# A change to a kernel

A Trainium2 kernel in raw Bass. Each change is traced through the code before it is run; then its result is given, and at the end why.

## The inputs

From the reference program:

~~~python
D_MODEL = 1024
BATCH = 1
SEQ = 256
DEPTH = 1
CONV_DIM = 512
CONV_WIDTH = 31
GLA_HEADS = 4
GLA_DK = 128
GLA_DV = 256
GLA_LOWRANK = 16
GLA_TAU = 16.0
GLA_CHUNK = 64
QK_DIM = GLA_HEADS * GLA_DK
V_DIM = GLA_HEADS * GLA_DV
N_BRANCH = 2
N_GROUPS = 4
EXPERTS_PER_GROUP = 8
N_EXPERTS = N_GROUPS * EXPERTS_PER_GROUP
TOP_K = 2
D_EXPERT = 512
EPS = 1e-6
N_MOD = 6
IN_SIZES = (2 * CONV_DIM, QK_DIM, QK_DIM, V_DIM, V_DIM, GLA_LOWRANK, N_BRANCH * D_MODEL)
IN_DIM = 2 * CONV_DIM + 2 * QK_DIM + 2 * V_DIM + GLA_LOWRANK + N_BRANCH * D_MODEL
ATTN_GROUPS = ((128, 1), (512, 4), (2048, 16))
N_ATTN_GROUPS = len(ATTN_GROUPS)
HEADS_PER_GROUP = 6
ATTN_HEADS = N_ATTN_GROUPS * HEADS_PER_GROUP
HEAD_DIM = 64
ATTN_WIDTH = ATTN_HEADS * HEAD_DIM
ATTN_OUT_WIDTH = HEADS_PER_GROUP * HEAD_DIM
REL_BUCKETS = 32
REL_MAX_DISTANCE = 2048
POOL_WINDOWS = (2, 4, 8, 16)
POOL_WIDTH = D_MODEL
POOL_GROUP = POOL_WIDTH // len(POOL_WINDOWS)
SSD_INNER = D_MODEL
SSD_HEAD_DIM = 64
def setup_inputs(seed=0):
    out = dict(first_inputs(seed))
    for name, value in second_inputs(seed + 1).items():
        if name != "x":
            out[name + "_2"] = value
    return out
def setup_inputs(seed=0):
    import zlib
    import numpy as np
    out = dict(_drawn_inputs(seed))
    spreads = {}
    factors = {'g_norm1': 3.339,
     'b_dw': 8.0,
     'g_conv_ln': 6.402,
     'b_conv_ln': 8.0,
     'b_conv_pw': 8.0,
     'b_a2': 8.0,
     'g_gla_norm': 6.684,
     'g_norm2': 2.878,
     'b_router_g': 8.0,
     'b_router_e': 8.0,
     'rel_bias_2': 7.733,
     'ln1_g_2': 3.582,
     'b_gate_2': 8.0,
     'ssd_conv_b_2': 4.74,
     'ssd_norm_w_2': 6.52,
     'ln2_g_2': 4.694,
     'ffn_conv_b_2': 4.837,
     'final_g_2': 25.873,
     'ssd_d_2': 49.206}
    for name, (base, spread) in spreads.items():
        noise = np.random.default_rng([zlib.crc32(name.encode()), seed]).standard_normal(out[name].shape)
        drawn = base * np.exp(spread * noise) if base else spread * noise
        out[name] = __import__('jax').numpy.asarray(drawn.astype(out[name].dtype))
    for name, factor in factors.items():
        out[name] = (out[name] * factor).astype(out[name].dtype)
    return out
~~~

## The kernel

This version passes the check below. Parts that the changes do not touch are left out, as marked.

~~~python
from contextlib import ExitStack
import concourse.bass as bass
from concourse import mybir
import numpy as np
F32 = mybir.dt.float32
F32R = mybir.dt.float32r
U32 = mybir.dt.uint32
ALU = mybir.AluOpType
ACT = mybir.ActivationFunctionType
AX = mybir.AxisListType.X
P = 128
S = 256
D = 1024
KT = D // P
NE = 32
NS = 3
SLOT = 2048
NU = 4
UNIT = 1024
WIDE = 4096
LEVELS = (32, 16, 8, 4, 2, 1)
WINDOWS = (2, 4, 8, 16)
IN1 = dict(a=0, gt=512, q=1024, k=1536, v=2048, r=3072, a1=4096, gates=4112)
IN2 = dict(q=0, k=1152, v=2304, pool=3456, z=4480, xbc=5504, dt=7040, gates=7056)
COLS = [("g_norm1", 8), ("g_norm2", 8), ("g_final", 8), ("c", 8), ("b_ada", 48), ("b_ada_f", 16),
        ("w_dw", 124), ("b_dw", 4), ("g_conv_ln", 4), ("b_conv_ln", 4), ("b_conv_pw", 8), ("g_gla_norm", 8),
        ("ln1_g_2", 8), ("b_gate_2", 24), ("pool_scale_2", 8), ("ssd_conv_w_2", 48), ("ssd_conv_b_2", 12),
        ("ssd_d_2", 8), ("ssd_norm_w_2", 8), ("ln2_g_2", 8), ("ffn_conv_w_2", 132), ("ffn_conv_b_2", 44),
        ("final_g_2", 8), ("router_b", 1), ("dt_bias", 16), ("a_log", 16), ("eps", 1), ("rtab", 18), ("w_a2", 512),
        ("w_a1", 128), ("w_dt", 128), ("w_r", 288)]
CONSTS = [("ident", 128), ("ones", 128), ("sel", 6), ("u128", 128), ("before", 128), ("invcnt", 4 * 256), ("iota", 64), ("down4", 4)]
CONSTS1 = [("u64", 128), ("masks", 7 * 128), ("oh", 3 * 384)]
CAP = 32
def spans(table):
    at, out = 0, {}
    for name, n in table:
        out[name] = (at, n)
        at += n
    return out, at
COL_AT, NCOLS = spans(COLS)
CONST_AT, NCONST = spans(CONSTS + CONSTS1)
NCONST0 = spans(CONSTS)[1]
CONSTS_FIRST = CONST_AT["u128"][0]
COLS_FIRST = COL_AT["w_a2"][0]
NCONST1 = spans(CONSTS1[:2])[1]
def constants():
    c = np.zeros((P, NCONST), np.float32)
    def put(name, v):
        at, n = CONST_AT[name]
        c[:v.shape[0], at:at + n] = v
    i = np.arange(P)
    put("ident", np.eye(P))
    put("ones", np.ones((P, P)))
    le = i[:, None] <= i[None, :]
    same = i[:, None] // 64 == i[None, :] // 64
    put("u64", (le & same) / 16.0)
    put("u128", le * 1.0)
    ms = []
    for m in LEVELS:
        blk = i[:, None] // (2 * m) == i[None, :] // (2 * m)
        ms.append(blk & (i[:, None] % (2 * m) < m) & (i[None, :] % (2 * m) >= m))
    ms.append(i[:, None] == i[None, :])
    put("masks", np.concatenate(ms, 1) * 1.0)
    t = np.arange(S) + 1
    put("invcnt", np.broadcast_to(np.concatenate([1.0 / np.minimum(t, w) for w in WINDOWS]), (P, 4 * S)))
    dist = 255 - np.arange(384)
    nf = np.maximum(dist, 1).astype(np.float32)
    large = 16 + (np.log(nf / np.float32(16)) / np.float32(np.log(2048 / 16)) * np.float32(16)).astype(np.int32)
    bucket = np.where(dist < 16, np.maximum(dist, 0), np.minimum(large, 31))
    oh = np.zeros((33, 3, 384))
    for g, (w, dil) in enumerate(((128, 1), (512, 4), (2048, 16))):
        ok = (dist >= 0) & (dist <= w) & (dist % dil == 0)
        oh[bucket[ok], g, np.arange(384)[ok]] = 1.0
        oh[32, g, ~ok] = -1e30
# ... lines 75 to 81 stand in the diff
    def __init__(self, name):
        self.name, self.sem, self.at, self.count = name, None, {}, 0
    def up(self, label=None, by=1):
        self.count += by
        self.at[label] = self.count
        return self.sem, by
    def __getitem__(self, label):
        return self.sem, self.at.get(label, 1)
    def now(self):
        return self.sem, self.count
class Blank:
    def skip(self, *a, **k):
        return self
    matmul = transpose = activation = tensor_tensor = tensor_scalar = scalar_tensor_tensor = skip
    tensor_copy = reciprocal = memset = dma_start = wait_ge = then_inc = reduce_max = reduce_sum = skip
    copy_predicated = max = max_index = alloc_register = reg_load = If_ne = skip
    def __enter__(self):
        return self
    def __exit__(self, *a):
        return None
class Piece:
    def __init__(self, n, name, i, width):
        self.n, self.name, self.i, self.width = n, name, i, width
        self.slot = None
def build(nc, T, out, scratch):
    ctx = ExitStack()
    with ctx:
        signals = []
        def signal(name):
            signals.append(Signal(name))
            return signals[-1]
        ARENA = 40870
        FINE = 12288
        arena = ctx.enter_context(nc.sbuf_tensor("arena", [P, ARENA], F32))
        with nc.sbuf_tensor("fine1", [P, FINE], F32R) as fine1:
            pass
        with nc.sbuf_tensor("above", [P, FINE], F32) as above:
            pass
        fine2 = ctx.enter_context(nc.sbuf_tensor("fine2", [P, FINE], F32R))
        idxb = ctx.enter_context(nc.sbuf_tensor("idxb", [P, 17], U32))
        banks = [ctx.enter_context(nc.psum_tensor(f"bank{i}", [P, 512], F32)) for i in range(8)]
        def shaped(v, *shape):
            names = "abcd"[:len(shape)]
            return v.rearrange(f"p ({' '.join(names)}) -> p {' '.join(names)}", **dict(zip(names, shape)))
        def flat(v):
            names = "abcd"[:len(v.shape) - 1]
            return v.rearrange(f"p {' '.join(names)} -> p ({' '.join(names)})")
        top = [0]
        def buf(n, *shape, at=None):
            if at is None:
                at = top[0]
                top[0] += n
            assert at + n <= ARENA, (at, n)
            v = arena[:, at:at + n]
            return shaped(v, *shape) if shape else v
        def repeat(v, n):
            return v.rearrange("p (o m) -> p o m", o=1).to_broadcast([P, n, v.shape[1]])
        def spread(v, n):
            return v.rearrange("p (m o) -> p m o", o=1).to_broadcast([P, v.shape[1], n])
        ring = [buf(SLOT) for _ in range(NS)]
        xbase = top[0]
        xT = buf(2048, 2, 1024)
        consts = buf(NCONST0)
        cols = buf(NCOLS)
        def col(name, i=0, n=1):
            at = COL_AT[name][0] + i
            return cols[:, at:at + n]
        h = buf(2048, 8, 256)
        u = buf(2048, 8, 256)
        mod = buf(64)
        am = buf(24)
        bias_row = buf(36)
        rstd_of = buf(2)
        perm = buf(16, 2, 8)
        aacc_at = top[0]
        aacc = buf(1024, 2, 512)
        base = top[0]
        sq = shaped(flat(xT), 8, 256)
        consts1_at = top[0]
        consts1 = buf(NCONST1)
# ... lines 162 to 204 left out
        ident, ones, u128, before = (const(n) for n in ("ident", "ones", "u128", "before"))
        invcnt = shaped(const("invcnt"), 4, 256)
        iota = const("iota")
# ... lines 208 to 223 left out
        rank = buf(64, 2, 32)
        slotn = buf(64, 2, 32)
        combO = buf(64, 2, 32)
        cnt = buf(2)
        uT_at = top[0]
        uT = buf(2048, 2, 1024)
        hot = buf(2 * 32 * CAP, 2, 32, CAP)
# ... lines 231 to 271 left out
        py = shaped(flat(p0)[:, 0:2048], 8, 256)
# ... lines 273 to 378 left out
        route, gathered, hid_v, expert_v, general_v, moe_h = (signal(n) for n in (
# ... lines 380 to 438 left out
        def tensor_program(e):
# ... lines 440 to 616 left out
            for li in range(7):
# ... lines 618 to 635 left out
                if li == 4:
                    ada_sums(10)
                    bank = misc(route, "bias")
# ... lines 639 to 716 left out
            bank = misc(route, "bias row")
            e.wait_ge(*route["bias"])
# ... lines 719 to 732 left out
            raw = misc(route, "columns")
# ... lines 734 to 745 left out
            e.wait_ge(*route["wr"])
# ... lines 747 to 763 left out
            bank = take(1, route, "count")
            spin(4, bank)
            e.wait_ge(*route["mask"])
# ... lines 767 to 779 left out
            e.wait_ge(*route["hot", 0])
# ... lines 781 to 783 left out
            for quad in range(8):
                i = quad % 2
                if quad == 4:
                    e.wait_ge(*route["flag"])
                    reg = e.alloc_register()
                    e.reg_load(reg, idxb[0:1, 16:17])
                for wn in range(2):
                    bank = take(wn, (silu_a, hid_v)[wn], quad)
                    for th in range(2):
                        slots = []
                        for pair in range(2):
                            s, slot, n = wide_of(quad, 4 * wn + 2 * th + pair)
                            e.wait_ge(*wide_in[s][n])
                            slots.append(slot)
                        if wn == 0:
                            if quad == 0 and th == 1:
                                gather_tokens(0, (1,))
                            e.wait_ge(*gathered[quad, th, 0])
                        for k in range(4):
                            if wn == 0 and k:
                                e.wait_ge(*gathered[(quad, th, k) if k < 3 else (quad, th)])
                            for x in range(4):
                                ins = e.matmul(bank[32 * x:32 * x + 32, :], xg[:, i, 4 * th + k, 32 * x:32 * x + 32],
                                               slots[x // 2][:, x % 2, k, :], start=th == 0 and k == 0, stop=th == 1 and k == 3,
                                               skip_group_check=True)
                        ins.then_inc(*up_made.up((quad, 4 * wn + 2 * th + 1)))
                if quad == 0:
                    ada_to_mod(2, bank=4)
                    e.wait_ge(*route["hot"])
                if quad < 7:
                    gather_tokens(quad + 1)
                bank = take(0, send_out, quad)
                e.wait_ge(*expert_v["send", quad])
                for tc in range(2):
                    ins = e.transpose(bank[:, tc * P:tc * P + P], sendw[:, i, tc, :], ident)
                ins.then_inc(*send_turned.up(quad))
                bank = take(1, hidT_out, quad)
                for j in range(4):
                    ins = e.transpose(bank[:, j * P:j * P + P], hid[:, j * P:j * P + P], ident)
                ins.then_inc(*hid_turned.up(quad))
                ob = [take(2 + n, (expert_a, expert_v)[n], ("ye", quad)) for n in range(2)]
                e.wait_ge(*hidT_out[quad])
                if quad == 7:
                    for k in range(4):
                        s, _, n = wide_of(quad, 8 + k)
                        slot = shaped(wides[s], 4, 1024)
                        spin(3, banks[1])
                        e.wait_ge(*wide_in[s][n])
                        for c in range(2):
                            for x in range(4):
                                ins = e.matmul(ob[c][32 * x:32 * x + 32, :], hidT[:, i, k, 32 * x:32 * x + 32],
                                               slot[:, x, 512 * c:512 * c + 512], start=k == 0, stop=k == 3, skip_group_check=True)
                        ins.then_inc(*down_made.up((quad, k)))
                for th in range(2 if quad < 7 else 0):
                    slots = []
                    for pair in range(2):
                        s, slot, n = wide_of(quad, 8 + 2 * th + pair)
                        e.wait_ge(*wide_in[s][n])
                        slots.append(slot)
                    for k in range(2):
                        for c in range(2):
                            for x in range(4):
                                ins = e.matmul(ob[c][32 * x:32 * x + 32, :], hidT[:, i, 2 * th + k, 32 * x:32 * x + 32],
                                               slots[x // 2][:, x % 2, k, 512 * c:512 * c + 512], start=th == k == 0,
                                               stop=th == k == 1, skip_group_check=True)
                    ins.then_inc(*down_made.up((quad, 2 * th + 1)))
                e.wait_ge(*send_out[quad])
                for m in range(8):
                    if quad == 0 and m % 2 == 0:
                        take(4 + m // 2, moe_h, m + 1)
                    if m == 0:
                        e.wait_ge(*expert_a["ye", quad])
                    if m == 4:
                        e.wait_ge(*expert_v["ye", quad])
                    if quad == m == 0:
                        e.wait_ge(*mod_out[2])
                    ins = e.matmul(banks[4 + m // 2][:, (m % 2) * 256:(m % 2) * 256 + 256], ye[:, i, m * P:m * P + P],
                                   sendT[:, i, :], start=quad == 0 and m % 2 == 0, stop=quad == 7, skip_group_check=True)
                    if quad == 7 and m % 2 and m < 7:
                        ins.then_inc(*sent.up(("end", m)))
                ins.then_inc(*sent.up(quad))
            with e.If_ne(reg, 0):
# ... lines 866 to 871 stand in the diff
                ins.then_inc(*general_t.up("combT"))
                e.wait_ge(*general_v["combT"])
                for e0 in range(0, NE, 2):
                    bank = banks[1 + e0 // 2 % 3]
                    if e0 >= 6:
                        e.wait_ge(*general_v["combB", e0 - 6])
                    for j in range(2):
                        ins = e.matmul(bank[:, j * 256:j * 256 + 256], ident[0:32, e0 + j:e0 + j + 1].to_broadcast([32, P]),
                                       combT[0:32, :], start=True, stop=True)
                    ins.then_inc(*general_t.up(("combB", e0)))
                e.wait_ge(*general_v["combB", NE - 2])
                e.wait_ge(*general_v["u"])
                for x in range(NE):
                    hb = x % 2
                    for wn in range(2):
                        s, slot, n = general_of(x, wn)
                        e.wait_ge(*general_in[s][n])
                    slots = [general_of(x, wn)[1] for wn in range(3)]
                    for g in range(2):
                        for wn in range(2):
                            bank = banks[2 * g + wn]
                            if x:
                                e.wait_ge(*(general_a["silu", x - 1, g] if wn == 0 else general_v["mul", x - 1, g]))
                            for j in range(2):
                                m = 2 * g + j
                                for k in range(KT):
                                    ins = e.matmul(bank[:, j * 256:j * 256 + 256], slots[wn][:, k, m * P:m * P + P], u[:, k, :],
                                                   start=k == 0, stop=k == KT - 1)
                            ins.then_inc(*general_t.up(("up", x, g, wn)))
                    s, slot, n = general_of(x, 2)
                    e.wait_ge(*general_in[s][n])
                    e.wait_ge(*general_v["hid", x, 1])
                    for m in range(8):
                        for k in range(4):
                            ins = e.matmul(banks[4 + m // 2][:, (m % 2) * 256:(m % 2) * 256 + 256], slots[2][:, k, m * P:m * P + P],
                                           hidG[:, hb, k, :], start=False, stop=x == NE - 1 and k == 3, skip_group_check=True)
                    ins.then_inc(*general_t.up(("down", x)))
                e.wait_ge(*general_t["down", NE - 1])
                e.wait_ge(*general_v["hid", NE - 1, 1])
                e.wait_ge(*general_a["silu", NE - 1, 1])
            state["misc"] = (3, 4, 5)
            advance("q2", 1)
            norm(2)
            norm_row(2)
            spin(6)
            norm(3, u)
            norm_row(3)
            spin(2)
            advance("q2", 4)
            advance("k2", 5)
            bank = misc(out_a, "v8")
            e.wait_ge(*ring_in[load_at["v8"] % NS]["v8"])
            e.wait_ge(*scaled_v[3, 7])
            for tc in range(2):
                for k in range(KT):
                    ins = e.matmul(bank[:, tc * P:tc * P + P], u[:, k, tc * P:tc * P + P], w_v8[:, k, :], start=k == 0,
                                   stop=k == KT - 1)
                if tc == 1:
                    ins.then_inc(*late.up("v8"))
                advance("v2", 1)
            bank = misc(dtx_v, "in")
            for tc in range(2):
                for k in range(KT):
                    ins = e.matmul(bank[:, 16 * tc:16 * tc + 16], u[:, k, tc * P:tc * P + P], wdt[:, k, :], start=k == 0,
                                   stop=k == KT - 1)
                if tc == 1:
                    ins.then_inc(*late.up("dt"))
                advance("v2", 1)
            flush()
            def make_scores(n):
                ic, hh = heads[n]
                nk = P * (ic + 1)
                if n == 0:
                    e.wait_ge(*out_a["q2", 4])
                    e.wait_ge(*out_v["k2", 4])
                for gs in ((0, 1), (2,)):
                    bank = misc(biased, (n, gs[0]))
                    for g in gs:
                        hd = 6 * g + hh
                        r0 = 64 * (hd % 2)
# ... lines 952 to 1151 left out
        def vector_program(e):
# ... lines 1153 to 1155 left out
            def ts(o, a, s_1, f1, s_2=None, f2=None):
                if f2 is None:
                    return e.tensor_scalar(o, a, s_1, None, f1)
                return e.tensor_scalar(o, a, s_1, s_2, f1, f2)
# ... lines 1160 to 1178 left out
            def move_out(p):
# ... lines 1180 to 1216 left out
                elif p.name == "up":
# ... lines 1218 to 1221 left out
                    for j, m in enumerate(ms):
                        ins = ts(cv[i][:, j, :], pads[i][:, j, 0:256], col("ffn_conv_w_2", 3 * m), ALU.mult, col("ffn_conv_b_2", m),
# ... lines 1224 to 1298 left out
            def scale(k):
                if k % 4 == 0:
                    e.wait_ge(*normed[0, k // 4])
                ts(u[:, k, :], sq[:, k, :], am[:, k:k + 1], ALU.mult, mod[:, k:k + 1], ALU.add).then_inc(*scaled_v.up((0, k)))
# ... lines 1303 to 1369 left out
            def conv_taps():
                e.wait_ge(*out_v["a", 1])
                e.wait_ge(*fills["zp"])
                for m in range(4):
                    ts(cacc[:, m, :], zp[:, m, 0:256], col("w_dw", m * 31), ALU.mult, col("b_dw", m), ALU.add).then_inc(
# ... lines 1375 to 1385 left out
            for li in range(7):
# ... lines 1387 to 1432 left out
                if li == 4:
                    e.wait_ge(*router["bias"])
                    rb = col("router_b")[0:36, :]
                    tt(rb, bank_of(route, "bias")[0:36, 0:1], rb, ALU.add).then_inc(*route.up("bias"))
                    tt(wr, wr, spread(am[:, 8:16], 36), ALU.mult).then_inc(*route.up("wr"))
# ... lines 1438 to 1440 left out
            ts(mu, bank_of(lnorm_v, "mu")[:, 0:256], 1.0 / 512, ALU.mult).then_inc(*lnorm_v.up("mu"))
# ... lines 1442 to 1447 left out
            for tc in range(2):
                for j in range(2):
                    ins = ts(on[:, tc, j * 256:j * 256 + 256], bank_of(o_norm, (tc, 0))[:, j * 256:j * 256 + 256],
# ... lines 1451 to 1480 left out
            e.tensor_copy(bias_row, bank_of(route, "bias row")[:, 0:36]).then_inc(*route.up("bias row"))
            advance("gla_o", 3)
            advance("w_out", 1)
            x_low("merged1", gates, 0)
            flush(2)
            x_low("merged1", gates, 1)
            advance("w_out", 3)
            flush()
            e.wait_ge(*out_v["w_out", 3])
            add_squares(3)
            e.wait_ge(*rstd_a[1])
            e.reciprocal(rstd_of, rstd_of).then_inc(*normed.up((1, "r")))
            def step(ins, label=None):
                ins.then_inc(*route.up(label))
                e.wait_ge(*route.now())
            def over(v, *shape):
                if len(shape) == 1:
                    return v.to_broadcast([P, 2, *shape])
                return v.rearrange("p t (x o) -> p t x o", o=1).to_broadcast([P, 2, *shape])
            def under(v, n):
                return v.rearrange("p t (o m) -> p t o m", o=1).to_broadcast([P, 2, n, v.shape[2]])
            def groups(v):
                return v.rearrange("p t (g e) -> p t g e", g=4)
            e.wait_ge(*consts_late[0])
            e.wait_ge(*router["columns"])
            e.wait_ge(*normed[1, "r"])
            e.wait_ge(*route["bias row"])
            raw = bank_of(route, "columns")
            logits = shaped(lgc[:, 0:72], 2, 36)
            stt(logits[:, 0, :], raw[:, 0:36], rstd_of[:, 0:1], bias_row, ALU.mult, ALU.add).then_inc(*route.up())
            step(stt(logits[:, 1, :], raw[:, 36:72], rstd_of[:, 1:2], bias_row, ALU.mult, ALU.add), "columns")
            l4, le = logits[:, :, 0:4], logits[:, :, 4:36]
            step(e.reduce_max(gm[:, :, 0], l4, AX))
            tt(ex, l4, over(gm, 4), ALU.subtract).then_inc(*route.up("ex"))
            step(tt(oh4, l4, over(gm, 4), ALU.is_equal))
            step(tt(t4, oh4, repeat(down4, 2), ALU.mult))
            step(e.reduce_max(mx[:, :, 0], t4, AX))
            step(tt(oh4, t4, over(mx, 4), ALU.is_equal))
            step(tt(groups(tmp), groups(le), over(oh4, 4, 8), ALU.mult), "logits")
            step(e.reduce_sum(sel8, tmp.rearrange("p t (g e) -> p t e g", g=4), AX))
            e.max(m8[:, 0, :], sel8[:, 0, :]).then_inc(*route.up())
            step(e.max(m8[:, 1, :], sel8[:, 1, :]))
            for tc in range(2):
                ins = e.max_index(idxb[:, 8 * tc:8 * tc + 8], m8[:, tc, :], sel8[:, tc, :]).then_inc(*route.up("best"))
            tt(ws[:, :, 0:1], m8[:, :, 1:2], m8[:, :, 0:1], ALU.subtract).then_inc(*route.up("gap"))
            e.wait_ge(*route["best"])
            step(e.tensor_copy(oi, shaped(idxb[:, 0:16], 2, 8)[:, :, 0:2]))
            tt(o1, repeat(iota[:, 0:8], 2), over(oi[:, :, 0:1], 8), ALU.is_equal).then_inc(*route.up())
            step(tt(o2, repeat(iota[:, 0:8], 2), over(oi[:, :, 1:2], 8), ALU.is_equal))
            step(tt(om, o1, o2, ALU.add))
            tt(groups(mask), over(oh4, 4, 8), under(om, 4), ALU.mult).then_inc(*route.up("mask"))
            e.wait_ge(*router["ranks"])
            e.wait_ge(*route["mask"])
            ranks = bank_of(route, "count")
            step(stt(slotn, shaped(ranks[:, 0:64], 2, 32), 1.0, mask, ALU.add, ALU.mult))
            def hot_of(e0, n):
                at = iota[:, 1:CAP + 1].rearrange("p (o x c) -> p o x c", o=1, x=1).to_broadcast([P, 2, n, CAP])
                return tt(hot[:, :, e0:e0 + n, :], over(slotn[:, :, e0:e0 + n], n, CAP), at, ALU.is_equal)
            hot_of(0, 4).then_inc(*route.up(("hot", 0)))
            def gather_tokens(quad):
                i = quad % 2
                for g in range(2):
                    e.wait_ge(*gather[quad, g])
                    if quad > 1 and g == 0:
                        e.wait_ge(*up_made[quad - 2, 7])
                    for j in range(4):
                        k = 4 * g + j
                        ts(xg[:, i, k, :], bank_of(gathered, (quad, g))[:, j * P:j * P + P], perm[:, 0, k:k + 1], ALU.mult,
                           perm[:, 1, k:k + 1], ALU.add).then_inc(*gathered.up((quad, g, j) if j < 3 else (quad, g)))
            e.wait_ge(*perm_in[0])
            gather_tokens(0)
            hot_of(4, 28).then_inc(*route.up("hot"))
            e.wait_ge(*route_a["ex"])
            e.reciprocal(wg, wg).then_inc(*route.up())
            e.wait_ge(*route_a["gap"])
            step(ts(ws[:, :, 2:3], ws[:, :, 1:2], 1.0, ALU.add))
            step(e.reciprocal(ws[:, :, 3:4], ws[:, :, 2:3]))
            step(tt(ws[:, :, 4:5], ws[:, :, 3:4], wg, ALU.mult))
            tt(o1, o1, over(ws[:, :, 4:5], 8), ALU.mult).then_inc(*route.up())
            step(tt(ws[:, :, 5:6], ws[:, :, 4:5], ws[:, :, 1:2], ALU.mult))
            step(tt(o2, o2, over(ws[:, :, 5:6], 8), ALU.mult))
            step(tt(o1, o1, o2, ALU.add))
            step(tt(groups(comb), over(oh4, 4, 8), under(o1, 4), ALU.mult), "comb")
# ... lines 1564 to 1571 stand in the diff
                if quad == 4:
                    e.wait_ge(*route["flag"])
                    reg = e.alloc_register()
                    e.reg_load(reg, idxb[0:1, 16:17])
                e.wait_ge(*silu_a[quad])
                e.wait_ge(*up_made[quad, 7])
                if quad:
                    e.wait_ge(*hid_turned[quad - 1])
                tt(hid.rearrange("p (t a) -> p a t", t=4), shaped(s1, P, 4), shaped(banks[1][:, :], P, 4), ALU.mult).then_inc(
                    *hid_v.up(quad))
                if quad == 0:
                    mod_of(2)
                    gain(2, "g_final", 56)
                if quad < 7:
                    gather_tokens(quad + 1)
                if quad > 1:
                    e.wait_ge(*send_turned[quad - 2])
                tt(sendw[:, i, :, :].rearrange("p t (e c) -> p t e c", e=4), hot[:, :, 4 * quad:4 * quad + 4, :],
                   comb[:, :, 4 * quad:4 * quad + 4].rearrange("p t (e o) -> p t e o", o=1).to_broadcast([P, 2, 4, CAP]),
                   ALU.mult).then_inc(*expert_v.up(("send", quad)))
                e.wait_ge(*down_made[quad, 3])
                if quad > 1:
                    e.wait_ge(*sent[quad - 2])
                e.tensor_copy(ye[:, i, 512:1024], banks[3][:, :]).then_inc(*expert_v.up(("ye", quad)))
            with e.If_ne(reg, 0):
                e.wait_ge(*sent[7])
                e.wait_ge(*general_t["row"])
                for g in range(2):
                    tt(u[:, 4 * g:4 * g + 4, :], repeat(banks[0][:, 256:512], 4), h[:, 4 * g:4 * g + 4, :], ALU.mult).then_inc(
                        *general_v.up(("u", g)))
                for k in range(KT):
                    e.wait_ge(*general_v["u", k // 4])
                    ts(u[:, k, :], u[:, k, :], am[:, 8 + k:9 + k], ALU.mult, mod[:, 24 + k:25 + k], ALU.add).then_inc(*general_v.up("u"))
                e.wait_ge(*general_t["combT"])
                e.tensor_copy(combT[0:32, :], banks[0][0:32, 0:256]).then_inc(*general_v.up("combT"))
                for e0 in range(0, NE, 2):
                    e.wait_ge(*general_t["combB", e0])
                    e.tensor_copy(combB[:, e0:e0 + 2, :], shaped(banks[1 + e0 // 2 % 3][:, :], 2, 256)).then_inc(
                        *general_v.up(("combB", e0)))
                e.wait_ge(*general_v["combB", NE - 2])
                for x in range(NE):
                    hb = x % 2
                    for g in range(2):
                        e.wait_ge(*general_a["silu", x, g])
                        e.wait_ge(*general_t["up", x, g, 1])
                        if x > 1:
                            e.wait_ge(*general_t["down", x - 2])
                        hv = hidG[:, hb, 2 * g:2 * g + 2, :]
                        tt(hv, shaped(sG[:, g, :], 2, 256), shaped(banks[2 * g + 1][:, :], 2, 256), ALU.mult).then_inc(
                            *general_v.up(("mul", x, g)))
                        e.wait_ge(*general_v["mul", x, g])
                        tt(hv, hv, combB[:, x:x + 1, :].to_broadcast([P, 2, 256]), ALU.mult).then_inc(*general_v.up(("hid", x, g)))
                e.wait_ge(*general_t["down", NE - 1])
                e.wait_ge(*general_v["hid", NE - 1, 1])
            e.wait_ge(*mod_out["am2"])
            for m in range(8):
                e.wait_ge(*sent[("end", m | 1) if m < 6 else 7])
                o = banks[4 + m // 2][:, (m % 2) * 256:(m % 2) * 256 + 256]
                stt(h[:, m, :], o, mod[:, 40 + m:41 + m], h[:, m, :], ALU.mult, ALU.add).then_inc(*moe_h.up(m))
            e.wait_ge(*moe_h[7])
            norm_apply(2, h)
            for k in range(KT):
                if k % 4 == 0:
                    e.wait_ge(*normed[2, k // 4])
                ts(h[:, k, :], sq[:, k, :], am[:, 16 + k:17 + k], ALU.mult, mod[:, 48 + k:49 + k], ALU.add).then_inc(*scaled_v.up((2, k)))
            advance("q2", 1)
            e.wait_ge(*scaled_v[2, 7])
            norm_apply(3, h)
            norm_split(3, "u2", lambda k: col("ln1_g_2", k))
            advance("q2", 4)
            for k in range(KT):
                ts(u[:, k, :], sq[:, k, :], col("ln1_g_2", k), ALU.mult).then_inc(*scaled_v.up((3, k)))
            advance("k2", 5)
            advance("v2", 4)
            flush()
            e.wait_ge(*late["dt"])
            tt(shaped(dtx, 2, 16), shaped(bank_of(dtx_v, "in")[:, 0:32], 2, 16), repeat(col("dt_bias", 0, 16), 2), ALU.add).then_inc(
                *dtx_v.up("in"))
            def soften(n):
                ic, hh = heads[n]
# ... lines 1652 to 1666 left out
                ts(mx, mx, -1.0, ALU.mult).then_inc(*soft_v.up(("max", n)))
# ... lines 1668 to 1747 left out
            for b in range(3):
                for m in range(4 * b, 4 * b + 4):
                    ts(xc[:, m, :], xb[:, m, 0:256], col("ssd_conv_w_2", 4 * m), ALU.mult, col("ssd_conv_b_2", m), ALU.add).then_inc(
# ... lines 1751 to 1770 left out
            def decayed(n):
# ... lines 1772 to 1785 left out
                for j in range(4):
                    ins = ts(Lb[:, j * P:j * P + P], bank[:, j * P:j * P + P],
# ... lines 1788 to 1891 left out
        def scalar_program(e):
# ... lines 1893 to 2111 left out
            e.wait_ge(*route["ex"])
# ... lines 2113 to 2115 left out
            e.wait_ge(*route["gap"])
            act(ws[:, :, 1:2], ws[:, :, 0:1], ACT.Exp).then_inc(*route_a.up("gap"))
            for quad in range(8):
                i = quad % 2
                if quad == 4:
                    e.wait_ge(*route["flag"])
                    reg = e.alloc_register()
                    e.reg_load(reg, idxb[0:1, 16:17])
# ... lines 2124 to 2135 left out
            with e.If_ne(reg, 0):
                e.wait_ge(*sent[7])
                for x in range(NE):
                    for g in range(2):
                        e.wait_ge(*general_t["up", x, g, 0])
                        if x:
                            e.wait_ge(*general_v["mul", x - 1, g])
                        act(sG[:, g, :], banks[2 * g][:, :], ACT.Silu).then_inc(*general_a.up(("silu", x, g)))
                e.wait_ge(*general_t["down", NE - 1])
                e.wait_ge(*general_v["hid", NE - 1, 1])
# ... lines 2146 to 2324 left out
        def sync_program(e):
# ... lines 2326 to 2430 left out
            for quad in range(8):
                if quad == 4:
                    e.wait_ge(*route["flag"])
                    reg = e.alloc_register()
                    e.reg_load(reg, idxb[0:1, 16:17])
# ... lines 2436 to 2492 left out
def lay_columns(inputs):
# ... lines 2494 to 2497 left out
    def pad(v):
        return np.concatenate([v, np.zeros((P - v.shape[0], v.shape[1]), np.float32)])
    def tiles(v):
        return v.reshape(-1, P, v.shape[1]).transpose(1, 0, 2).reshape(P, -1)
    def rows(v):
        return np.broadcast_to(v.reshape(1, -1), (P, v.size))
    a = {k: np.asarray(v) for k, v in inputs.items()}
    parts = {
        "w_dw": taps(a["w_dw"][0]), "ssd_conv_w_2": taps(a["ssd_conv_w_2"][0]),
        "ffn_conv_w_2": taps(a["ffn_conv_w_2"][0]),
        "ssd_d_2": fcol(np.repeat(a["ssd_d_2"][0], 64)),
        "router_b": pad(np.concatenate([a["b_router_g"][0], a["b_router_e"][0]]).reshape(-1, 1)),
        "dt_bias": rows(a["ssd_dt_bias_2"][0]), "a_log": rows(a["ssd_a_log_2"][0]),
        "eps": np.full((P, 1), 1e-6, np.float32),
        "rtab": pad(np.concatenate([a["rel_bias_2"], np.ones((1, 18), np.float32)])),
        "w_a2": pad(np.concatenate([a["w_a2"][0], a["b_a2"]])),
        "w_a1": tiles(a["w_in"][0][:, IN1["a1"]:IN1["a1"] + 16]),
        "w_dt": tiles(a["w_in_2"][0][:, IN2["dt"]:IN2["dt"] + 16]),
        "w_r": tiles(np.concatenate([a["w_router_g"][0], a["w_router_e"][0]], 1)),
# ... lines 2517 to 2522 left out
    return np.ascontiguousarray(np.concatenate(out, 1).astype(np.float32, copy=False))
def kernel(**inputs):
# ... lines 2525 to 2527 left out
    arrays = {n: np.ascontiguousarray(np.asarray(inputs[n])) for n in DIRECT}
    arrays["cols"] = lay_columns(inputs)
    arrays["consts"] = constants()
    arrays["final_row"] = np.ascontiguousarray(np.broadcast_to(np.asarray(inputs["final_g_2"]).reshape(1, D), (P, D)))
# ... lines 2532 to 2540 left out
~~~

## The check

Each version is built for the chip and then run in the instruction-level simulator with its race detector on. The run must end, and the outputs must be finite and agree with the reference within bounds. A version can fail by a data race, a semaphore race, a deadlock, NaN or inf, wrong values, a read of memory that it has not written, or a refusal by the build. The simulator fills memory that was never written with NaN and refuses most reads of bytes that still belong to an earlier tile.

## Change 1, to the kernel above

~~~diff
--- before.py
+++ after.py
@@ -75,7 +75,7 @@
     put("oh", oh.reshape(33, -1))
     put("before", (i[:, None] < i[None, :]) * 1.0)
     put("sel", (i[:, None] % 32 == np.arange(6)[None, :]) * 1.0)
-    put("iota", np.broadcast_to(np.arange(64), (P, 64)))
+    put("iota", np.broadcast_to(np.where(np.arange(64) < 9, np.arange(64), -7), (P, 64)))
     put("down4", np.broadcast_to(4 - np.arange(4), (P, 4)))
     return c
 class Signal:
@@ -866,6 +866,7 @@
                 for tc in range(2):
                     ins = as_row(banks[0][:, 256 + tc * P:256 + tc * P + P], tc)
                 ins.then_inc(*general_t.up("row"))
+                e.wait_ge(*general_v["u", 1])
                 e.wait_ge(*route["combO"])
                 for tc in range(2):
                     ins = e.transpose(banks[0][0:32, tc * P:tc * P + P], combO[:, tc, :], ident)
@@ -1564,8 +1565,8 @@
             step(e.tensor_copy(rank, shaped(ranks[:, 0:64], 2, 32)))
             e.wait_ge(*router["count"])
             step(e.reduce_max(cnt[:, 0:1], ranks[:, 64:96], AX), "count")
-            ts(idxb[:, 16:17], cnt[:, 0:1], CAP + 0.5, ALU.is_gt).then_inc(*route.up("flag"))
-            step(ts(combO, rank, CAP - 0.5, ALU.is_gt))
+            ts(idxb[:, 16:17], cnt[:, 0:1], 8.5, ALU.is_gt).then_inc(*route.up("flag"))
+            step(ts(combO, rank, 7.5, ALU.is_gt))
             step(tt(combO, combO, comb, ALU.mult), "combO")
             for quad in range(8):
                 i = quad % 2
~~~

### Trace

1. Hunks in order.
 - `constants()`: `iota` keeps 0..8 in columns 0..8 and holds -7 in columns 9..63. Width stays 64, so no layout moves.
 - Tensor program, inside `If_ne(reg, 0)`: a new `e.wait_ge(*general_v["u", 1])` after the `row` increment and before the `combO` transposes into `banks[0][0:32, 0:256]`.
 - Vector program: the flag in `idxb[:, 16:17]` compares with 8.5 instead of 32.5; `combO` compares `rank` with 7.5 instead of 31.5.

2. Printed readers of `iota`. `o1` and `o2` read `iota[:, 0:8]`, still 0..7. `hot_of` reads `iota[:, 1:CAP + 1]`, columns 1..32: now 1..8, then 24 copies of -7. `slotn = (ranks + 1) * mask`, so it is 0 for a token not routed and 1 or more for a routed one. Does -7 ever match? No value of `slotn` is negative, so slots 8..31 of each expert are all zero.

3. Is the split complete and disjoint? Rank 7 gives `slotn` 8, matching column 8: compact path. `7 > 7.5` is false, so its `combO` is 0. Rank 8 gives 9, no match; `8 > 7.5` is true, so `combO = comb`. An unrouted token has comb 0. A maximum count of 8 gives flag 0 and has no rank 8; a count of 9 gives flag 1. No assignment is lost or added twice.

4. Empty slots: gathered zeros become `perm[:, 1, k]` in `xg`, finite, and `sendw` multiplies by hot = 0. They contribute nothing.

5. How often is the branch taken? 256 tokens times 2 is 512 assignments over 32 experts, average 16, so some count exceeds 8 always. The flag is 1 on every input, and the general path must stand up in full. All engines shown load the register after `route["flag"]`, whose increment sits on the writing instruction.

6. The new wait. `general_v` counts: `("u",0)`=1, `("u",1)`=2, eight `"u"` reach 10, `combT`=11, `combB` 12..27. The tensor wait is for 2. Vector needs `sent[7]` and `general_t["row"]`, both incremented earlier on the tensor queue, so there is no cycle. What does it guard? Vector reads `banks[0][:, 256:512]` in the two `tt` calls; the transposes write the same bank in quadrant 0. The Trainium skill's PSUM page says different engines on one bank and quadrant collide even at disjoint columns. Value 2 means both reads are finished. Closed.

7. `combB` banks: e0=0,2,4 use banks 1,2,3; e0=6 returns to bank 1 after `combB,0`; e0=30 uses bank 1 after `combB,24`. First use: bank 1 is freed by `hidT_out[7]`, bank 2 by `expert_a["ye",7]`, bank 3 by `expert_v["ye",7]`, all waited. Bank 0 was freed by `send_out[7]` before `as_row`.

8. Expert x=0: up matmuls write banks 0..3 after `combB,30` (which follows `combT` and u on the vector queue) and after `"u"`. At x=1, g=0 bank 0 waits `silu,0,0`, bank 1 waits `mul,0,0`. x=31 does the same with 30. The two start groups in a bank run one after the other, so the second clearing bits harms no open sum. `sG[:, g]` is rewritten only after `mul,x-1,g`. `hidG[:, hb]` is rewritten after `down,x-2`; down x waits `hid,x,1`. The in-place second `tt` waits `mul,x,g`.

9. Do the down matmuls add onto the compact sums? In banks 4..7, quad 0 uses start on even m only; odd m overwrites into cleared bits, and later quads add. Down uses `start=False` and the bits are already set by the quads, so it adds. Vector leaves its branch only after `general_t["down", NE-1]`, before the `stt` reads of banks 4..7. Scalar waits likewise, and tensor waits the last hid and silu before reusing bank 3.

10. Input `u`: `h` times the row scale, then `am[:, 8 + k]` and `mod[:, 24 + k]`, each second op waiting on its group. `combT` row e broadcast through the `ident` column gives expert e's weight per token, so the weighted hidden value is right.

11. Unseen: `general_of`, the load waits of the sync branch, and what `combB`, `hidG`, `sG` and `combT` share memory with. Their deciding lines are left out, so a race there is neither shown nor excluded.

12. Weighing: thresholds and constants agree at 8 tokens, and no printed fault remains. The riskiest new access is the pair of `combO` transposes into bank 0 beside vector's reads; `e.wait_ge(*general_v["u", 1])` closes it. The remaining risk is the now certain general path's unseen buffers and loads. The forecast is a run that ends with agreeing values.

Verdict before the run: it passes the check (chance of passing: 80 in 100).

### Result

The version passed the check.

## Why change 1 passed

A near version failed with a data race:

~~~text
PsumBankConflict: PSUM bank conflict (core 0): DVE READ(bank0) and the earlier PE WRITE(bank0) both use PSUM bank 0, partitions 0-31, and nothing orders them: the earlier instruction is PE instruction #2986 and engine DVE is only synchronized with PE instructions through #2984.
Prior Instruction I-8608 :  PE Matmult out=[dt.float32@bank0_set+128:[[512, 32], [1, 128]]] in=[dt.float32@arena_set+8192:[[40870, 128], [1, 128]], dt.float32@arena_set+17528:[[40870, 128], [1, 32]]] start_tensor_calc=True stop_tensor_calc=True is_transpose=True tile_size=(128, 32) tile_position=(0, 0)  update:S[general_products]++1
[cut]
~~~

From that version to this one:

~~~diff
--- before.py
+++ after.py
@@ -867,4 +867,5 @@
                     ins = as_row(banks[0][:, 256 + tc * P:256 + tc * P + P], tc)
                 ins.then_inc(*general_t.up("row"))
+                e.wait_ge(*general_v["u", 1])
                 e.wait_ge(*route["combO"])
                 for tc in range(2):
~~~

The threshold of 8 makes the general branch run on every input: 512 assignments over 32 experts average 16. The change also keeps the split exact. `iota` columns 1..8 match `slotn` 1..8, while `rank > 7.5` sends the rest to `combO`.

The easiest place to break is bank 0. After `general_t["row"]`, vector reads `banks[0][:, 256:512]` in the two `tt` calls that form `u`. The tensor engine then transposes `combO` into `banks[0][0:32, 0:256]`: different columns, but the same bank and first quadrant.

The near version lacked `e.wait_ge(*general_v["u", 1])`. Its message names PE write #2986, a transpose at bank 0 column 128 over 32 columns of input, which is the `tc == 1` one. DVE was synchronized only through #2984, likely the `row` instruction. The DVE instruction is not named; likely it is one of the `tt` reads, since the `combT` copy waits for `general_t["combT"]`.

With the wait, the transposes start only at `general_v` value 2, when both reads have completed. The deciding rule, that engines must be ordered by bank and quadrant, comes from the message and agrees with the Trainium skill's page on PSUM.

The kernel before the change has the same unguarded lines. What protected it is likely the flag of `CAP + 0.5`, which left the branch untaken on the test's inputs.

The trace in hindsight. The forecast was right. Step 6 decided it: it named the `combO` transposes beside the two `tt` reads of bank 0, and value 2 of `general_v` as the guard. Recounted, the signal runs 1, 2, 10, 11, then 12 to 27, and the -7 columns inside `hot_of` number 24. Step 11 rested on left-out lines: `general_of`, the sync branch's loads, and the memory under `combB`, `hidG`, `sG` and `combT`. The passing run settles those doubts for the simulator on the tested input, not for the chip.

To carry over. When a change makes a rarely taken branch run, check every PSUM bank in it for one engine still reading while another writes other columns of the same bank and quadrant, and find the wait that orders the write after the read.
